# A change to a kernel

A Trainium2 kernel in Tile. Each change is traced through the code before it is run; then its result is given, and at the end why.

## The inputs

From the reference program:

~~~python
D_MODEL = 1024
BATCH = 1
SEQ = 2048
DEPTH = 2
N_META = 16
BLOCK = 128
META_PAD = BLOCK - N_META
HEAD_DIM = 64
ROPE_THETA = 10000.0
NORM_EPS = 1e-6
NEG_INF = -1e30
SWA_HEADS = D_MODEL // (2 * HEAD_DIM)
SWA_KV_HEADS = SWA_HEADS // 4
SWA_GROUP = SWA_HEADS // SWA_KV_HEADS
SWA_WINDOW = 128
SWA_WIDTH = SWA_HEADS * HEAD_DIM
SWA_KV_WIDTH = SWA_KV_HEADS * HEAD_DIM
CONV_CHANNELS = D_MODEL // 2
CONV_WIDTH = 31
CONV_LN_EPS = 1e-5
SB_HEADS = D_MODEL // HEAD_DIM
SB_WIDTH = SB_HEADS * HEAD_DIM
AB_SPLITS = (SWA_WIDTH, SWA_KV_WIDTH, SWA_KV_WIDTH, SWA_WIDTH, 2 * CONV_CHANNELS, CONV_CHANNELS)
AB_IN = sum(AB_SPLITS)
AB_MIX = SWA_WIDTH + CONV_CHANNELS
SB_SPLITS = (SB_WIDTH, SB_WIDTH, SB_WIDTH, SB_WIDTH)
SB_IN = sum(SB_SPLITS)
N_EVEN = (DEPTH + 1) // 2
N_ODD = DEPTH // 2
kernel_name = "hybrid_swa_conformer_stickbreaking_trunk"
_drawn_inputs = setup_inputs
def setup_inputs(seed: int = 0) -> dict:
    key = jax.random.key(seed)
    ks = jax.random.split(key, 16)
    f32 = jnp.float32
    nrm = lambda k, s: jax.random.normal(k, s, dtype=f32)
    return {
        "x": nrm(ks[0], (BATCH, SEQ, D_MODEL)),
        "meta_tokens": nrm(ks[1], (N_META, D_MODEL)),
        "ab_pre_norm": 1.0 + 0.05 * nrm(ks[2], (N_EVEN, D_MODEL)),
        "ab_w_in": nrm(ks[3], (N_EVEN, D_MODEL, AB_IN)) * D_MODEL ** -0.5,
        "ab_sinks": nrm(ks[4], (N_EVEN, SWA_HEADS)),
        "ab_conv_w": nrm(ks[5], (N_EVEN, CONV_WIDTH, CONV_CHANNELS)) * CONV_WIDTH ** -0.5,
        "ab_conv_b": 0.02 * nrm(ks[6], (N_EVEN, CONV_CHANNELS)),
        "ab_conv_ln_g": 1.0 + 0.05 * nrm(ks[7], (N_EVEN, CONV_CHANNELS)),
        "ab_conv_ln_b": 0.02 * nrm(ks[8], (N_EVEN, CONV_CHANNELS)),
        "ab_w_pw2": nrm(ks[9], (N_EVEN, CONV_CHANNELS, CONV_CHANNELS)) * CONV_CHANNELS ** -0.5,
        "ab_w_out": nrm(ks[10], (N_EVEN, AB_MIX, D_MODEL)) * AB_MIX ** -0.5,
        "ab_post_norm": 1.0 + 0.05 * nrm(ks[11], (N_EVEN, D_MODEL)),
        "sb_pre_norm": 1.0 + 0.05 * nrm(ks[12], (N_ODD, D_MODEL)),
        "sb_w_in": nrm(ks[13], (N_ODD, D_MODEL, SB_IN)) * D_MODEL ** -0.5,
        "sb_w_out": nrm(ks[14], (N_ODD, SB_WIDTH, D_MODEL)) * SB_WIDTH ** -0.5,
        "sb_post_norm": 1.0 + 0.05 * nrm(ks[15], (N_ODD, D_MODEL)),
    }
def setup_inputs(seed=0):
    import zlib
    import numpy as np
    out = dict(_drawn_inputs(seed))
    spreads = {}
    factors = {'ab_sinks': 8.0, 'ab_conv_ln_b': 3.337}
    for name, (base, spread) in spreads.items():
        noise = np.random.default_rng([zlib.crc32(name.encode()), seed]).standard_normal(out[name].shape)
        drawn = base * np.exp(spread * noise) if base else spread * noise
        out[name] = __import__('jax').numpy.asarray(drawn.astype(out[name].dtype))
    for name, factor in factors.items():
        out[name] = (out[name] * factor).astype(out[name].dtype)
    return out
~~~

## The kernel

This version passes the check below. Parts that the changes do not touch are left out, as marked.

~~~python
from contextlib import ExitStack, nullcontext
from itertools import cycle
import numpy as np
import concourse.bass as bass
import concourse.tile as tile
from concourse import mybir
from concourse.masks import make_identity
F32 = mybir.dt.float32
F32R = mybir.dt.float32r
I32 = mybir.dt.int32
AF = mybir.ActivationFunctionType
ALU = mybir.AluOpType
PSUM = bass.MemoryType.PSUM
DRAM = bass.MemoryType.DRAM
P = 128
D = 1024
KB = D // P
SEQ = 2048
NM = 16
T = SEQ + NM
HD = 64
NT = SEQ // P
HALF = 32
CW = 31
NQ = 4
NPR = 8
NB0 = 22
SBH = 16
LAG = 3
NE = 6
PRE0 = 1
PRE1 = 3
HTAGS = (("raw", "wh", "wl", "wh", "wl"), ("raw", "wh", "wl", "wh", "wl"))
HP = 0
LW = 600.0
EB = 3
NEPS = 1e-6
LEPS = 1e-5
NEG = -1e30
MAGIC = 0x5F3759DF
SUBS = [[(0, 272), (272, 384), (656, 384)], [(1040, 512), (1552, 512)]]
def tok0(t):
    return 0 if t == 0 else NM + (t - 1) * P
def toks(t):
    return NM if t == 0 else P
def interleave_min(main, fill):
    interleave(fill, main)
def interleave(main, fill):
    tm = sum(w for w, _ in main) or 1.0
    tf = sum(w for w, _ in fill)
    m = f = 0.0
    fill = list(fill)
    i = 0
    for w, fn in main:
        fn()
        m += w
        while i < len(fill) and f + fill[i][0] * 0.5 <= m / tm * tf:
            f += fill[i][0]
            fill[i][1]()
# ... lines 60 to 62 left out
class Trunk:
    def __init__(self, tc, a):
        self.tc, self.nc, self.a = tc, tc.nc, a
    def rsqrt(self, pool, out, src, scale, eps, n, eng=None):
        nc = self.nc
        e = eng or nc.vector
        m = pool.tile([P, n], F32, tag="rs_m", name="rs_m")
        t = pool.tile([P, n], F32, tag="rs_t", name="rs_t")
        e.tensor_scalar(m, src, scale, eps, ALU.mult, ALU.add)
        nc.vector.tensor_scalar(out.bitcast(I32), m.bitcast(I32), -0.5, float(MAGIC), ALU.mult, ALU.add)
        for _ in range(3):
            e.tensor_tensor(t, out, out, ALU.mult)
            if e is nc.vector:
                e.scalar_tensor_tensor(t, t, -0.5, m, ALU.mult, ALU.mult)
                e.scalar_tensor_tensor(out, t, 1.5, out, ALU.add, ALU.mult)
            else:
                e.tensor_tensor(t, t, m, ALU.mult)
                e.tensor_scalar(t, t, -0.5, 1.5, ALU.mult, ALU.add)
                e.tensor_tensor(out, out, t, ALU.mult)
    def split(self, hi, lo, src):
        self.nc.gpsimd.tensor_scalar(hi, src, 1.0, 0.0, ALU.mult, ALU.add)
        self.nc.vector.tensor_tensor(lo, src, hi, ALU.subtract)
    def mv(self, out, src):
        self.nc.sync.dma_start(out.bitcast(F32), src.bitcast(F32))
    def mm3(self, out, sh, sl, mh, ml, first, last):
        mm = self.nc.tensor.matmul
        mm(out, sh, mh, start=first, stop=False)
        mm(out, sh, ml, start=False, stop=False)
        mm(out, sl, mh, start=False, stop=last)
    def dram(self, name, shape, dt):
        if name not in self.drams:
            self.drams[name] = self.dp.tile(shape, dt, name=name)
        return self.drams[name]
    def bcast(self, pool, src, name):
        t = pool.tile([P, D], F32, name=name)
        self.nc.sync.dma_start(t, src.partition_broadcast(P))
        return t
    def hsrc(self, t):
        return self.a["meta"] if t == 0 else self.a["x"][(t - 1) * P : t * P, :]
    def pool(self, stack, name, bufs, **k):
        return stack.enter_context(self.tc.tile_pool(name=name, bufs=bufs, reuse_waits="tile", **k))
    def consts(self, ctx):
        cp = self.pool(ctx, "cp", 1, side="left")
        self.ident = cp.tile([P, P], F32, name="ident")
        make_identity(self.nc, self.ident)
        self.h1 = self.dram("h1", [T, D], F32)
        self.hT1 = self.dram("hT1", [P, KB, T], F32)
        self.pj, self.pz, self.pt, self.pav = (self.pool(ctx, n, b, space=PSUM) for n, b in (("pj", 2), ("pz", 3), ("pt", 2), ("pav", 1)))
    def bank(self, which, name):
        pool = getattr(self, which)
        return pool.tile([P, 512], F32, tag=which, name=name)
    def transpose_to(self, xs, n, hi, lo=None):
        nc = self.nc
        for g in range(2):
            pt = self.bank("pz", "tp").rearrange("p (k q) -> p k q", k=4)
            for k in range(4):
                kk = 4 * g + k
                nc.tensor.transpose(pt[:, k, :n], xs[:n, kk * P : kk * P + P], self.ident[:n, :n])
            nc.scalar.copy(hi[:, 4 * g : 4 * g + 4], pt[:, :, :n])
            if lo is not None:
                nc.vector.tensor_tensor(lo[:, 4 * g : 4 * g + 4], pt[:, :, :n], hi[:, 4 * g : 4 * g + 4], ALU.subtract)
    def layer0(self, after=None):
        tc, nc, a = self.tc, self.nc, self.a
        HALO = CW - 1
# ... lines 127 to 134 left out
        wsl = self.dram("wsl", [NB0, P, KB, P], F32R)
        left, right = ExitStack(), ExitStack()
        c0, w2, w3 = (self.pool(left, n, b, side="left") for n, b in (("c0", 1), ("w2", 2), ("w3", 3)))
        masks = []
        for i, n in ((0, NM), (1, NM + P), (2, NM + 2 * P)):
            m = c0.tile([P, n], F32, name=f"mask{i}")
            masks.append(m)
        cv = c0.tile([P, 3, 4], F32, name="cv")
        nsink = c0.tile([P, 8], F32, name="nsink")
        zv = c0.tile([P, 4, P], F32, name="zv")
        pwd = [self.dram(f"pw{i}d", [2, P, KB, P], F32R) for i in "hl"]
        pww = self.pool(left, "pww", 2, side="left")
        big = self.pool(right, "hT", 2, side="right")
        early = right.enter_context(ExitStack())
        s1c, s1, s3 = (self.pool(early, n, b, side="right") for n, b in (("s1c", 1), ("s1", 2), ("s3", 3)))
        gpre = self.bcast(s1c, a["pre0"], "gpre")
        cw = s1c.tile([P, 4, CW], F32, name="cw")
        uh = s1c.tile([P, 4, HALO], F32, name="uh")
        def chunk(c):
            t_lo, t_hi = (0, 5) if c == 0 else (1 + 4 * c, 5 + 4 * c)
            tiles = list(range(t_lo, t_hi))
            return tiles, tok0(t_lo), sum(toks(t) for t in tiles)
        hts = {}
        wo = []
        def wout_half():
            wo.append([big.tile([P, KB, 528], F32R, tag=f"hT{i}", name=f"wo{i}").rearrange("p a b -> p (a b)")[:, : 4 * D].rearrange("p (k d) -> p k d", k=4) for i in "hl"])
        def wout_part(pool, tag, k, hi):
            raw = pool.tile([P, D], F32, tag=tag, name="rawo0")
            nc.sync.dma_start(raw, a["w_out0"][:, k])
            h, l = (w[:, k % 4] for w in wo[k // 4])
            hi(h, raw)
            nc.vector.tensor_tensor(l, raw, h, ALU.subtract)
        def prep(c, t, eng=nc.gpsimd):
            tiles, base, TC = chunk(c)
            if c not in hts:
                hts[c] = tuple(big.tile([P, KB, 528], F32R, tag=f"hT{i}", name=f"hT{i}") for i in "hl")
            hTh, hTl = hts[c]
            n, o = toks(t), tok0(t) - base
            ss = s1.tile([P, 1], F32, tag="ss", name="ss")
            rstd = s1.tile([P, 1], F32, tag="rstd", name="rstd")
            xt = s1.tile([P, D], F32, tag="xt", name="xt")
            nc.sync.dma_start(xt[:n], self.hsrc(t))
            xs = s3.tile([P, D], F32, tag="xs", name="xs")
            if n < P:
                nc.vector.memset(ss, 1.0)
            nc.scalar.activation(xs[:n], xt[:n], AF.Square, accum_out=ss[:n])
            self.rsqrt(s1, rstd, ss, 1.0 / D, NEPS, 1, eng)
            nc.vector.scalar_tensor_tensor(xs[:n], xt[:n], rstd[:n], gpre[:n], ALU.mult, ALU.mult)
            self.transpose_to(xs, n, hTh[:, :, o : o + n], hTl[:, :, o : o + n])
        def stage1(c):
            tiles, base, TC = chunk(c)
            subs = [(0, 272), (272, 256)] if c == 0 else [(0, 512)]
            bg = []
            steps = []
            st = {}
            def run_bg(n):
                for _ in range(min(n, len(bg))):
                    bg.pop(0)()
            def start():
                st["ctab"] = ctab = s1c.tile([P, 528], F32, tag="ctab", name="ctab")
                st["stab"] = stab = s1c.tile([P, 528], F32, tag="stab", name="stab")
                nc.sync.dma_start(ctab[:, :TC], a["ctab"][:, base : base + TC])
                nc.sync.dma_start(stab[:, :TC], a["stab"][:, base : base + TC])
                st["h"], st["l"] = hts.pop(c)
            steps.append((0.0, start))
            def proj(m, evac):
                wh = pww.tile([P, KB, P], F32R, tag="wh", name="wh")
                wl = pww.tile([P, KB, P], F32R, tag="wl", name="wl")
                if c == 0:
                    raw = s3.tile([P, KB, P], F32, tag="xs", name="raw")
                    nc.sync.dma_start(raw, a["w_in0"][m])
                    self.split(wh, wl, raw)
                    self.mv(wsh[m], wh)
                    self.mv(wsl[m], wl)
                else:
                    self.mv(wh, wsh[m])
                    self.mv(wl, wsl[m])
                for s0, sn in subs:
                    ps = self.bank("pj", "pj")
                    for k in range(KB):
                        self.mm3(ps[:, :sn], wh[:, k], wl[:, k], st["h"][:, k, s0 : s0 + sn], st["l"][:, k, s0 : s0 + sn], k == 0, k == KB - 1)
                    evac(ps[:, :sn], s0, sn)
            def conv(j, u, y):
                def first():
                    nc.vector.tensor_scalar(y[:, :TC], u[:, :TC], cw[:, j, 0:1], cv[:, 0, j : j + 1], ALU.mult, ALU.add)
                def tap(w):
                    return lambda: nc.vector.scalar_tensor_tensor(y[:, :TC], u[:, w : w + TC], cw[:, j, w : w + 1], y[:, :TC], ALU.mult, ALU.add)
                bg.append(first)
                bg.extend(tap(w) for w in range(1, CW))
                bg.append(lambda: nc.sync.dma_start(yd[j, :, base : base + TC], y[:, :TC]))
            def glu_b(j):
                sg = s1.tile([P, 528], F32, tag="sg", name="sg")
                st["sg"] = sg
                proj(14 + j, lambda ps, s0, sn: nc.scalar.activation(sg[:, s0 : s0 + sn], ps, AF.Sigmoid))
                run_bg(CB)
            def glu_a(j):
                sg = st["sg"]
                u = s1.tile([P, HALO + 528], F32, tag="u", name="u")
                y = s1.tile([P, 528], F32, tag="y", name="y")
                nc.gpsimd.tensor_scalar(u[:, :HALO], uh[:, j], 1.0, 0.0, ALU.mult, ALU.add)
                proj(10 + j, lambda ps, s0, sn: nc.vector.tensor_tensor(u[:, HALO + s0 : HALO + s0 + sn], ps, sg[:, s0 : s0 + sn], ALU.mult))
                nc.gpsimd.tensor_scalar(uh[:, j], u[:, TC : TC + HALO], 1.0, 0.0, ALU.mult, ALU.add)
                conv(j, u, y)
                run_bg(CB)
            def rope(m, dst):
                qr = s1.tile([P, 528], F32, tag="qr", name="qr")
                qs = s1.tile([P, 528], F32, tag="qs", name="qs")
                proj(m, lambda ps, s0, sn: nc.scalar.copy(qr[:, s0 : s0 + sn], ps))
                for b in range(4):
                    nc.sync.dma_start(qs[b * 32 : b * 32 + 32, :TC], qr[(b ^ 1) * 32 : (b ^ 1) * 32 + 32, :TC])
                nc.vector.tensor_tensor(qr[:, :TC], qr[:, :TC], st["ctab"][:, :TC], ALU.mult)
                nc.vector.tensor_tensor(qs[:, :TC], qs[:, :TC], st["stab"][:, :TC], ALU.mult)
                nc.vector.tensor_tensor(qr[:, :TC], qr[:, :TC], qs[:, :TC], ALU.add)
                nc.sync.dma_start(dst, qr[:, :TC])
                run_bg(CB)
            def vproj():
                vr = s1.tile([P, 528], F32, tag="qr", name="vr")
                proj(5, lambda ps, s0, sn: nc.scalar.copy(vr[:, s0 : s0 + sn], ps))
                for t in tiles:
                    n, o = toks(t), tok0(t) - base
                    pt = self.bank("pt", "pt_v")
                    nc.tensor.transpose(pt[:n, :P], vr[:, o : o + n], self.ident)
                    vt = s1.tile([P, P], F32, tag="vt", name="vt")
                    nc.scalar.copy(vt[:n], pt[:n, :P])
                    nc.sync.dma_start(vd[:n, t], vt[:n])
                if c == 0:
                    for r in range(4):
                        for kv in range(2):
                            hh = 2 * r + kv
                            nc.sync.dma_start(zv[hh * NM : hh * NM + NM, r, kv * HD : kv * HD + HD], vd[:NM, 0, kv * HD : kv * HD + HD])
                run_bg(CB)
            def gate(dst, m, j):
                gt = s1.tile([P, 528], F32, tag="qs", name="gt")
                def ev_g(ps, s0, sn):
                    sg = s1.tile([P, 528], F32, tag="sg", name="sg")
                    nc.scalar.activation(sg[:, :sn], ps, AF.Sigmoid)
                    nc.vector.tensor_tensor(gt[:, s0 : s0 + sn], ps, sg[:, :sn], ALU.mult)
                proj(m + j, ev_g)
                nc.sync.dma_start(dst[j, :, base : base + TC], gt[:, :TC])
                run_bg(CB)
            M = lambda fn, *x: steps.append((1.0, lambda: fn(*x)))
            q = lambda r: M(rope, r, qd[r, :, base : base + TC])
            glu = lambda j: (M(glu_b, j), M(glu_a, j))
            glu(0)
            M(rope, 4, kd[:, base : base + TC])
            M(vproj)
            q(0)
            glu(1)
            q(1)
            q(2)
            q(3)
            glu(2)
            for j in range(3):
                M(gate, gad, 6, j)
            glu(3)
            M(gate, gad, 6, 3)
            nxt = chunk(c + 1)[0] if c + 1 < NQ else []
            for j in range(4):
                M(gate, gbd, 18, j)
            for i, t in zip((19, 15, 11, 7), nxt[::-1]):
                steps.insert(i, (0.0, lambda t=t: prep(c + 1, t)))
            if c == NQ - 1:
                steps.insert(7, (0.0, wout_half))
                for k in range(4):
                    steps.insert(9 + 4 * k, (0.0, lambda k=k: wout_part(s3, "xs", k, lambda h, r: nc.gpsimd.tensor_scalar(h, r, 1.0, 0.0, ALU.mult, ALU.add))))
            steps.append((0.0, lambda: run_bg(len(bg))))
            return steps
        def swa(t):
            n, o = toks(t), tok0(t)
            kind = min(t, 2)
            nk = (NM, NM + P, NM + 2 * P)[kind]
            nb = kind
            S = {}
            def scores():
                S["qT"] = qT = w2.tile([P, 4, P], F32, tag="qT", name="qT")
                nc.sync.dma_start(qT[:, :, :n], qd[:, :, o : o + n].rearrange("r p t -> p r t"))
                S["ga"] = ga = w2.tile([P, 4, P], F32, tag="ga", name="ga")
                nc.sync.dma_start(ga[:, :, :n], gad[:, :, o : o + n].rearrange("r p t -> p r t"))
                kT = w2.tile([P, NM + 2 * P], F32, tag="kT", name="kT")
# ... lines 314 to 318 left out
                if nb:
                    S["vt"] = vt = w2.tile([P, 2, P], F32, tag="vt0", name="vt0")
                    nc.sync.dma_start(vt[:, :nb], vd[:, t - nb + 1 : t + 1])
                S["mx"] = mx = w2.tile([P, 8], F32, tag="mx", name="mx")
                S["p"] = p = w2.tile([P, 8, NM + 2 * P], F32, tag="p", name="p")
                for hh in range(8):
                    r, kv = hh // 2, hh % 2
                    ps = self.bank("pz", "s")
                    nc.tensor.matmul(ps[:n, :nk], qT[kv * HD : kv * HD + HD, r, :n], kT[kv * HD : kv * HD + HD, :nk], start=True, stop=True)
                    nc.vector.tensor_tensor_reduce(p[:n, hh, :nk], ps[:n, :nk], masks[kind][:n], 1.0, NEG, ALU.add, ALU.max, mx[:n, hh : hh + 1])
            def soft():
                p, mx = S["p"], S["mx"]
                l = w2.tile([P, 8], F32, tag="l", name="l")
                nm = w2.tile([P, 8], F32, tag="nm", name="nm")
                es = w2.tile([P, 8], F32, tag="es", name="es")
                nc.vector.scalar_tensor_tensor(nm[:n], mx[:n], -0.125, nsink[:n], ALU.mult, ALU.min)
                nc.vector.tensor_tensor(es[:n], nm[:n], nsink[:n], ALU.subtract)
                nc.scalar.activation(es[:n], es[:n], AF.Exp)
                for hh in range(8):
                    nc.scalar.activation(p[:n, hh, :nk], p[:n, hh, :nk], AF.Exp, bias=nm[:n, hh : hh + 1], scale=0.125, accum_out=l[:n, hh : hh + 1])
                nc.vector.tensor_tensor(l[:n], l[:n], es[:n], ALU.add)
                nc.vector.reciprocal(l[:n], l[:n])
                S["pmc"] = pmc = w2.tile([P, 8, NM], F32, tag="pmc", name="pmc")
                for hh in range(8):
                    nc.gpsimd.tensor_scalar(p[:n, hh, :nk], p[:n, hh, :nk], l[:n, hh : hh + 1], None, ALU.mult)
                nc.gpsimd.tensor_scalar(pmc[:n], p[:n, :, :NM], 1.0, 0.0, ALU.mult, ALU.add)
            def values():
                p, pmc = S["p"], S["pmc"]
                pt = self.bank("pt", "pt_m")
                pm = w2.tile([P, P], F32, tag="pm", name="pm")
                nc.tensor.transpose(pt[:, :n], pmc[:n].rearrange("p a b -> p (a b)"), self.ident[:n, :n])
                nc.scalar.copy(pm[:, :n], pt[:, :n])
                av = self.bank("pav", "av")
                for r in range(4):
                    nc.tensor.matmul(av[:, r * n : r * n + n], zv[:, r], pm[:, :n], start=(r == 0), stop=not nb, skip_group_check=True)
                for bi in range(nb):
                    co = NM + bi * P
                    pTs = []
                    for kv in range(2):
# ... lines 358 to 360 left out
                        pT = w2.tile([P, 512], F32, tag="pT", name="pT")
                        nc.scalar.copy(pT, pt)
                        pTs.append(pT)
                    for kv in range(2):
                        nc.tensor.matmul(av[kv * HD : kv * HD + HD], S["vt"][:, bi, kv * HD : kv * HD + HD], pTs[kv], start=False, stop=(bi == nb - 1), skip_group_check=True)
                mt = w2.tile([P, 4, P], F32, tag="mt", name="mt", bufs=1)
# ... lines 367 to 369 left out
        def cbranch(ut):
            b0 = tok0(ut[0])
            N = sum(toks(t) for t in ut)
            S = {}
            def stats():
                yl = w2.tile([P, 4, 272], F32, tag="yl", name="yl", bufs=1)
                nc.sync.dma_start(yl[:, :, :N], yd[:, :, b0 : b0 + N].rearrange("r p t -> p r t"))
                mv = w2.tile([P, 3, 2], F32, tag="mv", name="mv")
                nc.vector.memset(mv, 1.0)
                S["yns"] = yns = []
                for i, t in enumerate(ut):
                    n, o = toks(t), tok0(t) - b0
                    pt = self.bank("pt", "pt_y")
                    for j in range(4):
                        nc.tensor.transpose(pt[:n, j * P : j * P + P], yl[:, j, o : o + n], self.ident)
                    st = w2.tile([P, 6], F32, tag="bst", name="bst")
                    nc.vector.bn_stats(st[:n], pt[:n])
                    nc.vector.bn_aggr(mv[:n, i], st[:n])
                    yn = w3.tile([P, 512], F32, tag="yn", name="yn")
                    nc.scalar.copy(yn[:n], pt[:n])
                    yns.append(yn)
                cr = w2.tile([P, 3], F32, tag="cr", name="cr")
                self.rsqrt(w2, cr, mv[:, :, 1], 1.0, LEPS, 3, nc.gpsimd)
                for i, t in enumerate(ut):
                    n = toks(t)
                    nc.vector.tensor_scalar(yns[i][:n], yns[i][:n], mv[:n, i, 0:1], cr[:n, i : i + 1], ALU.subtract, ALU.mult)
            def act():
                yns = S["yns"]
                S["ch"] = ch = w2.tile([P, 4, 272], F32R, tag="ch", name="ch", bufs=1)
                S["cl"] = cl = w2.tile([P, 4, 272], F32R, tag="cl", name="cl", bufs=1)
                for j in range(4):
                    pt = self.bank("pt", "pt_c")
                    for i, t in enumerate(ut):
                        n, o = toks(t), tok0(t) - b0
                        nc.tensor.transpose(pt[:, o : o + n], yns[i][:n, j * P : j * P + P], self.ident[:n, :n])
                    sg = w2.tile([P, 272], F32, tag="csg", name="csg")
                    tt = w2.tile([P, 272], F32, tag="ctt", name="ctt")
                    nc.scalar.activation(sg[:, :N], pt[:, :N], AF.Sigmoid, bias=cv[:, 2, j : j + 1], scale=cv[:, 1, j : j + 1])
                    nc.scalar.activation(tt[:, :N], pt[:, :N], AF.Identity, bias=cv[:, 2, j : j + 1], scale=cv[:, 1, j : j + 1])
                    nc.vector.tensor_tensor(tt[:, :N], tt[:, :N], sg[:, :N], ALU.mult)
                    nc.scalar.copy(ch[:, j, :N], tt[:, :N])
                    nc.vector.tensor_tensor(cl[:, j, :N], tt[:, :N], ch[:, j, :N], ALU.subtract)
            def pw():
                ch, cl = S["ch"], S["cl"]
                gb = w2.tile([P, 4, 272], F32, tag="gb", name="gb", bufs=1)
                nc.sync.dma_start(gb[:, :, :N], gbd[:, :, b0 : b0 + N].rearrange("r p t -> p r t"))
                for m in range(4):
                    if m % 2 == 0:
                        wh = pww.tile([P, KB, P], F32R, tag="wh", name="pwh")
                        wl = pww.tile([P, KB, P], F32R, tag="wl", name="pwl")
                        self.mv(wh, pwd[0][m // 2])
                        self.mv(wl, pwd[1][m // 2])
                    ps = self.bank("pj", "pw")
                    for k in range(4):
                        kk = 4 * (m % 2) + k
                        self.mm3(ps[:, :N], wh[:, kk], wl[:, kk], ch[:, k, :N], cl[:, k, :N], k == 0, k == 3)
                    tt = w2.tile([P, 272], F32, tag="ctt", name="mc")
                    nc.vector.tensor_tensor(tt[:, :N], ps[:, :N], gb[:, m, :N], ALU.mult)
                    nc.sync.dma_start(md[4 + m, :, b0 : b0 + N], tt[:, :N])
            return stats, act, pw
        pend = []
        def stage2(c, flush=False):
            tiles, _, _ = chunk(c)
            k = len(tiles) - 2
            sw = [swa(t) for t in tiles]
            units = {k - 1: tiles[:k], len(tiles) - 1: tiles[k:]}
            seq = [sw[0][0]]
            marks = {}
            for i in range(len(tiles)):
                seq.append(sw[i][1])
                if i + 1 < len(tiles):
                    seq.append(sw[i + 1][0])
                seq.append(sw[i][2])
                if i in units:
                    marks[len(seq) - 1] = units[i]
            steps = []
            for i, fn in enumerate(seq):
                steps.append((1.0, fn))
                for p in pend:
                    p[0] -= 1
                while pend and pend[0][0] <= 0:
                    steps.append((1.0, pend.pop(0)[1]))
                if i in marks:
                    f = cbranch(marks[i])
                    pend.extend([[1, f[0]], [3, f[1]], [5, f[2]]])
            if flush:
                steps.extend((1.0, p[1]) for p in pend)
                pend.clear()
            return steps
        CB = 6
        for t in chunk(0)[0]:
            prep(0, t, nc.vector)
        s = stage1(0)
        for i, n in ((0, NM), (1, NM + P), (2, NM + 2 * P)):
            nc.sync.dma_start(masks[i], a[f"mask{i}"])
        nc.sync.dma_start(cv, a["cv"])
        nc.sync.dma_start(nsink, a["sinks"].partition_broadcast(P))
        nc.vector.tensor_scalar(nsink, nsink, -1.0, None, ALU.mult)
        nc.gpsimd.memset(zv, 0.0)
        nc.gpsimd.memset(uh, 0.0)
        nc.sync.dma_start(cw, a["cw"])
        for w, f in s:
            f()
        for m in range(2):
            raw = s3.tile([P, KB, P], F32, tag="xs", name="rawp")
            nc.sync.dma_start(raw, a["w_pw2"][m])
            wh = pww.tile([P, KB, P], F32R, tag="wh", name="pwh")
            wl = pww.tile([P, KB, P], F32R, tag="wl", name="pwl")
            self.split(wh, wl, raw)
            self.mv(pwd[0][m], wh)
            self.mv(pwd[1][m], wl)
        for c in range(NQ - 1):
            interleave(stage1(c + 1), stage2(c))
        early.close()
        b1, b2 = self.pool(right, "b1", 1, side="right"), self.pool(right, "b2", 2, side="right")
        gpost = self.bcast(b1, a["post0"], "gpost")
        gpre1 = self.bcast(b1, a["pre1"], "gpre1")
        wout_half()
        for k in range(4, KB):
            wout_part(b2, "bx", k, nc.scalar.copy)
        def outp(t):
            n, o = toks(t), tok0(t)
            S = {}
            def mm(nh):
                if nh == 0:
                    mi = b1.tile([P, KB, P], F32, tag="mi", name="mi")
                    nc.sync.dma_start(mi[:, :, :n], md[:, :, o : o + n].rearrange("k p t -> p k t"))
                    S["mh"] = mh = b2.tile([P, KB, P], F32R, tag="hh", name="mh")
                    S["ml"] = ml = b2.tile([P, KB, P], F32R, tag="hl", name="ml")
                    nc.scalar.copy(mh[:, :, :n], mi[:, :, :n])
                    nc.vector.tensor_tensor(ml[:, :, :n], mi[:, :, :n], mh[:, :, :n], ALU.subtract)
                    S["yt"] = b2.tile([P, D], F32, tag="yt", name="yt")
                mh, ml = S["mh"], S["ml"]
                w = slice(nh * 512, nh * 512 + 512)
                ps = self.bank("pj", "po")
                for k in range(KB):
                    self.mm3(ps[:n], mh[:, k, :n], ml[:, k, :n], wo[k // 4][0][:, k % 4, w], wo[k // 4][1][:, k % 4, w], k == 0, k == KB - 1)
                nc.scalar.copy(S["yt"][:n, w], ps[:n])
            def post():
                yt = S["yt"]
                xt = b2.tile([P, D], F32, tag="bx", name="bx")
                nc.sync.dma_start(xt[:n], self.hsrc(t))
                ss = b2.tile([P, 2], F32, tag="ss", name="ss")
                if n < P:
                    nc.vector.memset(ss, 1.0)
                rstd = b2.tile([P, 2], F32, tag="rstd", name="rstd")
                xs = b2.tile([P, D], F32, tag="xs", name="xs")
                nc.scalar.activation(xs[:n], yt[:n], AF.Square, accum_out=ss[:n, 0:1])
                self.rsqrt(b2, rstd[:, 0:1], ss[:, 0:1], 1.0 / D, NEPS, 1)
                nc.vector.scalar_tensor_tensor(yt[:n], yt[:n], rstd[:n, 0:1], gpost[:n], ALU.mult, ALU.mult)
                nc.vector.tensor_tensor(xt[:n], xt[:n], yt[:n], ALU.add)
                nc.sync.dma_start(self.h1[o : o + n, :], xt[:n])
                nc.scalar.activation(xs[:n], xt[:n], AF.Square, accum_out=ss[:n, 1:2])
                self.rsqrt(b2, rstd[:, 1:2], ss[:, 1:2], 1.0 / D, NEPS, 1)
                nc.vector.scalar_tensor_tensor(xs[:n], xt[:n], rstd[:n, 1:2], gpre1[:n], ALU.mult, ALU.mult)
                S["xs"] = xs
            def fin():
                ho = b1.tile([P, KB, P], F32, tag="ho", name="ho")
                self.transpose_to(S["xs"], n, ho[:, :, :n])
                nc.sync.dma_start(self.hT1[:, :, o : o + n], ho[:, :, :n])
            return mm, post, fin
        steps = []
        ops = [outp(t) for t in range(chunk(NQ - 1)[0][-1] + 1)]
        for t in range(len(ops) + 2):
            if t < len(ops):
                steps.append((1.0, lambda t=t: ops[t][0](0)))
            if t > 1:
                steps.append((0.0, ops[t - 2][2]))
            if t < len(ops):
                steps.append((1.0, lambda t=t: ops[t][0](1)))
            if 0 < t <= len(ops):
                steps.append((0.0, ops[t - 1][1]))
        n_early = 4 * max(0, len(ops) - NE)
        interleave(stage2(NQ - 1, True), steps[:n_early])
        left.close()
        if after:
            interleave(steps[n_early:-3], after(b2, ("hh", "hl")))
            steps[-2][1]()
            for n, i in ((PRE0, -3), (PRE1, -1)):
                for _ in range(n):
                    self.first.pop(0)[1]()
                steps[i][1]()
        else:
            interleave(steps[n_early:], [])
        right.close()
    def layer1_pools(self):
        self.l1 = ExitStack()
        self.hb = self.pool(self.l1, "hT1", 1, side="left")
        self.lw = self.pool(self.l1, "lw", 2, side="left")
    def load_half(self, hf):
        s0 = (0, NM + 8 * P)[hf]
        th = self.hb.tile([P, KB, NM + 8 * P], F32R, tag="th", name="th")
        tl = self.hb.tile([P, KB, NM + 8 * P], F32R, tag="tl", name="tl")
        steps = []
        tags = cycle(HTAGS[hf])
        def piece(c0, cn, k0, k1):
            tag = next(tags)
            raw = self.lw.tile([P, D], F32, tag=tag, name="hraw", bufs=1 if tag == "raw" else 2)
            r = raw[:, : (k1 - k0) * cn].rearrange("p (k c) -> p k c", k=k1 - k0)
            self.nc.sync.dma_start(r, self.hT1[:, k0:k1, c0 : c0 + cn])
            w = slice(c0 - s0, c0 - s0 + cn)
            self.split(th[:, k0:k1, w], tl[:, k0:k1, w], r)
        for c0, cn in SUBS[hf]:
            kn = D // cn
            for k0 in range(0, KB, kn):
                steps.append((1.0, lambda c0=c0, cn=cn, k0=k0, k1=min(KB, k0 + kn): piece(c0, cn, k0, k1)))
        return (th, tl, s0), steps
    def behind(self):
        g = self.gates
        return self.tc.issue_after(g[-1 - LAG]) if len(g) > LAG else nullcontext()
    def ev(self, i, dt=F32):
        pool, tags, n, bufs = self.evs
        return pool.tile([P, n], dt, tag=tags[i], name=f"ev{i}", bufs=bufs)
    def after0(self, pool, tags):
# ... lines 584 to 594 left out
        def proj(p, hf):
            steps = []
            W = {}
            def wload(m):
                raw = lw.tile([P, KB, P], F32, tag="raw", name="raw1", bufs=1)
                nc.sync.dma_start(raw, self.a["w_in1"][m])
                wh = lw.tile([P, KB, P], F32R, tag="wh", name="wh1")
                wl = lw.tile([P, KB, P], F32R, tag="wl", name="wl1")
                self.split(wh, wl, raw)
                return wh, wl
            def unit(m, c0, n, evac):
                def go():
                    th, tl, h0 = H[hf]
                    if m not in W:
                        W[m] = wload(m)
                    wh, wl = W[m]
                    ps = self.bank("pj", "pj1")
                    s = slice(c0 - h0, c0 - h0 + n)
                    with self.behind():
                        for k in range(KB):
                            self.mm3(ps[:, :n], wh[:, k], wl[:, k], th[:, k, s], tl[:, k, s], k == 0, k == KB - 1)
                    with self.tc.high_priority(offset=HP):
                        evac(ps[:, :n], c0, n)
                steps.append((float(n), go))
            def ev_split(dst):
                def ev(ps, c0, n):
                    hi = self.ev(0, F32R)
                    lo = self.ev(1, F32R)
                    nc.scalar.copy(hi[:, :n], ps)
                    nc.vector.tensor_tensor(lo[:, :n], ps, hi[:, :n], ALU.subtract)
                    self.mv(dst[0][p, :, c0 : c0 + n], hi[:, :n])
                    self.mv(dst[1][p, :, c0 : c0 + n], lo[:, :n])
                return ev
            def ev_v(ps, c0, n):
                vr = self.ev(0)
                nc.scalar.copy(vr[:, :n], ps)
                vo = self.ev(1).rearrange("p (a b) -> p a b", b=P)
                t0 = 0 if c0 == 0 else 1 + (c0 - NM) // P
                ts_ = [t for t in range(t0, NT + 1) if tok0(t) < c0 + n]
                for i, t in enumerate(ts_):
                    o, m = tok0(t) - c0, toks(t)
                    pt = self.bank("pt", "ptv1")
                    nc.tensor.transpose(pt[:m, :P], vr[:, o : o + m], self.ident)
                    nc.scalar.copy(vo[:m, i], pt[:m, :P])
                if t0 == 0:
                    nc.sync.dma_start(vd[p, :NM, 0], vo[:NM, 0])
                    nc.sync.dma_start(vd[p, :, 1 : len(ts_)], vo[:, 1 : len(ts_)])
                else:
                    nc.sync.dma_start(vd[p, :, t0 : t0 + len(ts_)], vo[:, : len(ts_)])
            def ev_g(ps, c0, n):
                sg = self.ev(0)
                gt = self.ev(1)
                nc.scalar.activation(sg[:, :n], ps, AF.Sigmoid)
                nc.vector.tensor_tensor(gt[:, :n], ps, sg[:, :n], ALU.mult)
                nc.sync.dma_start(gd[p, :, c0 : c0 + n], gt[:, :n])
            for m, ev in ((8 + p, ev_split(kd)), (p, ev_split(qd)), (16 + p, ev_v), (24 + p, ev_g)):
                for c0, n in SUBS[hf]:
                    unit(m, c0, n, ev)
            return steps
# ... lines 654 to 656 left out
    def layer1(self):
# ... lines 658 to 661 left out
        c1, w2, w3, w4 = (self.pool(self.l1, n, b, side="right") for n, b in (("c1", 1), ("r2", 2), ("r3", 3), ("r4", 4)))
        zvm = [c1.tile([P, 4, P], F32, name=f"zvm{i}") for i in range(2)]
# ... lines 664 to 668 left out
        def attn(p, hf):
            steps = []
            S = {}
            nt = 8 * (hf + 1)
            zv = zvm[p % 2]
            def start():
                S["k"] = ks = []
                n = NM + nt * P
                for h in range(2):
                    kst = w4.tile([P, T], F32R, tag="kst", name="kst")
                    for i in range(2):
                        self.mv(kst[i * HD : i * HD + HD, :n], kd[i][p, h * HD : h * HD + HD, :n])
                    ks.append(kst)
                S["v"] = vt = w2.tile([P, NT, P], F32, tag="vt1", name="vt1")
                nc.sync.dma_start(vt[:, :nt], vd[p, :, 1 : nt + 1])
                for j in range(4):
                    for h in range(2):
                        r = (2 * j + h) * NM
                        nc.sync.dma_start(zv[r : r + NM, j, h * HD : h * HD + HD], vd[p, :NM, 0, h * HD : h * HD + HD])
            def group(g):
                q0 = NM + g * 4 * P
                S["g"] = gt = w2.tile([P, 512], F32, tag="g1", name="g1")
                nc.sync.dma_start(gt, gd[p, :, q0 : q0 + 512])
                S["av"] = self.bank("pav", "av1")
                S["am"] = w2.tile([P, 4, 2, NM], F32, tag="am", name="am")
                S["started"] = [False, False]
# ... lines 695 to 708 left out
            def qload(m):
                q0 = NM + m * 2 * P
                S["q"] = qs = []
                for h in range(2):
                    for i in range(2):
                        qt = w2.tile([P, 256], F32R, tag=f"q{h}{i}", name="qt")
                        for j in range(2):
                            self.mv(qt[j * HD : j * HD + HD], qd[i][p, h * HD : h * HD + HD, q0 : q0 + 256])
                        qs.append(qt)
            def pair_steps(m):
                es = edges(2 * m + 2)
                steps.append((0.0, lambda: qload(m)))
                carry = c1.tile([P, 4], F32, tag="carry", name="carry", bufs=2)
                qc0 = (2 * m % 4) * P
                def chunk(ei):
# ... lines 724 to 730 left out
                    for h in range(2):
                        for x in range(2):
# ... lines 733 to 739 left out
                            om = w3.tile([P, 512], F32, tag="om", name="om")
                            be = w2.tile([P, 512], F32, tag=f"be{h}{x}", name="be")
                            P_ = w3.tile([P, 513], F32, tag="S", name="S")
# ... lines 743 to 757 left out
                    for c in range(0, b1 - b0, 2):
                        cw = min(2, b1 - b0 - c)
                        aTs = []
                        for h in range(2):
# ... lines 762 to 770 left out
                            aT = w4.tile([P, 512], F32, tag="aT", name="aT")
# ... lines 772 to 786 left out
            def finish(g):
                av = S["av"]
                pt = self.bank("pt", "ptm")
                nc.tensor.transpose(pt[:, :P], S["am"].rearrange("p a b c -> p (a b c)"), self.ident)
                amT = w2.tile([P, P], F32, tag="amT", name="amT")
                nc.scalar.copy(amT, pt[:, :P])
                for j in range(4):
                    nc.tensor.matmul(av[:, j * P : j * P + P], zv[:, j], amT, start=False, stop=(j == 3), skip_group_check=True)
                og = c1.tile([P, 512], F32, tag="og", name="og")
                nc.vector.tensor_tensor(og, av, S["g"], ALU.mult)
                nc.sync.dma_start(od[p, :, g * 512 : g * 512 + 512], og)
# ... lines 798 to 804 left out
        O = {}
        def out_load():
            O["h"] = woh = self.hb.tile([P, KB, D], F32R, tag="th", name="woh")
            O["l"] = wol = self.hb.tile([P, KB, D], F32R, tag="tl", name="wol")
            for k in range(KB):
                raw = lw.tile([P, D], F32, tag="raw", name="rawo", bufs=1)
                nc.sync.dma_start(raw, a["w_out1"][:, k])
                self.split(woh[:, k], wol[:, k], raw)
        def outp(t):
            S = {}
            def mm(nh):
                if nh == 0:
                    o = lw.tile([P, NPR, P], F32, tag="raw", name="o1", bufs=1)
                    nc.sync.dma_start(o, od[:, :, t * P : t * P + P].rearrange("a p t -> p a t"))
                    S["h"] = oh = lw.tile([P, NPR, P], F32R, tag="wh", name="oh")
                    S["l"] = ol = lw.tile([P, NPR, P], F32R, tag="wl", name="ol")
                    self.split(oh, ol, o)
                    S["y"] = w4.tile([P, 2, D], F32, tag="kst", name="hy")
# ... lines 823 to 828 left out
            def post():
                ht, yt = S["y"][:, 0], S["y"][:, 1]
                ss = w2.tile([P, 1], F32, tag="ss", name="ss1")
                rstd = w2.tile([P, 1], F32, tag="rstd", name="rstd1")
                xs = w2.tile([P, D], F32, tag="vt1", name="xs1")
                nc.scalar.activation(xs, yt, AF.Square, accum_out=ss)
                self.rsqrt(w2, rstd, ss, 1.0 / D, NEPS, 1)
                nc.vector.scalar_tensor_tensor(yt, yt, rstd, gpost, ALU.mult, ALU.mult)
                nc.vector.tensor_tensor(xs, ht, yt, ALU.add)
                nc.sync.dma_start(a["out"][t * P : t * P + P, :], xs)
            return [(512.0, lambda: mm(0)), (512.0, lambda: mm(1)), (0.0, post)]
        def load1():
            H[1], steps = self.load_half(1)
            return [(LW, f) for _, f in steps]
# ... lines 843 to 863 left out
def _lay(inputs):
# ... lines 865 to 889 left out
    out["ctab"] = c(np.tile(cos, (4, 1)))
    out["stab"] = c(np.tile(np.concatenate([-sin, sin]), (2, 1)))
# ... lines 892 to 898 left out
def trunk(tc, a):
    with ExitStack() as ctx:
        t = Trunk(tc, a)
        t.drams = {}
        t.dp = ctx.enter_context(tc.tile_pool(name="dp", bufs=1, space=DRAM))
        t.consts(ctx)
        t.layer0(t.after0)
        t.layer1()
def kernel(**inputs):
    import concourse.bacc as bacc
    from concourse.bass_utils import run_bass_kernel_spmd
    arrays = _lay(inputs)
    nc = bacc.Bacc("TRN2", target_bir_lowering=False, num_devices=1)
    a = {n: nc.dram_tensor(f"in_{n}", v.shape, mybir.dt.from_np(v.dtype), kind="ExternalInput").ap() for n, v in arrays.items()}
    a["out"] = nc.dram_tensor("out_0", (SEQ, D), F32, kind="ExternalOutput").ap()
    with tile.TileContext(nc, schedule_with_timeline_sim=True) as tc:
        trunk(tc, a)
    r = run_bass_kernel_spmd(nc, [{f"in_{n}": v for n, v in arrays.items()}], core_ids=[0])
    return r.results[0]["out_0"].reshape(1, SEQ, D)
~~~

## The check

Each version is built for the chip and then run in the instruction-level simulator with its race detector on. The run must end, and the outputs must be finite and agree with the reference within bounds. A version can fail by a data race, a semaphore race, a deadlock, NaN or inf, wrong values, a read of memory that it has not written, or a refusal by the build. The simulator fills memory that was never written with NaN and refuses most reads of bytes that still belong to an earlier tile. Tile gives a tile its slot at its first write; tiles of one tag take their slots in the order in which the code first writes them, while other ready work may be reordered; a deadlock over slots is found when the kernel is built.

## Change 1, to the kernel above

~~~diff
--- before.py
+++ after.py
@@ -147,7 +147,7 @@
         big = self.pool(right, "hT", 2, side="right")
         early = right.enter_context(ExitStack())
         s1c, s1, s3 = (self.pool(early, n, b, side="right") for n, b in (("s1c", 1), ("s1", 2), ("s3", 3)))
-        gpre = self.bcast(s1c, a["pre0"], "gpre")
+        gpre = s1c.tile([P, D], F32, name="gpre")
         cw = s1c.tile([P, 4, CW], F32, name="cw")
         uh = s1c.tile([P, 4, HALO], F32, name="uh")
         def chunk(c):
@@ -164,23 +164,33 @@
             h, l = (w[:, k % 4] for w in wo[k // 4])
             hi(h, raw)
             nc.vector.tensor_tensor(l, raw, h, ALU.subtract)
-        def prep(c, t, eng=nc.gpsimd):
+        def prep(c, ts_, eng=nc.gpsimd, xts=None):
             tiles, base, TC = chunk(c)
             if c not in hts:
                 hts[c] = tuple(big.tile([P, KB, 528], F32R, tag=f"hT{i}", name=f"hT{i}") for i in "hl")
             hTh, hTl = hts[c]
-            n, o = toks(t), tok0(t) - base
-            ss = s1.tile([P, 1], F32, tag="ss", name="ss")
-            rstd = s1.tile([P, 1], F32, tag="rstd", name="rstd")
-            xt = s1.tile([P, D], F32, tag="xt", name="xt")
-            nc.sync.dma_start(xt[:n], self.hsrc(t))
-            xs = s3.tile([P, D], F32, tag="xs", name="xs")
-            if n < P:
+            m = len(ts_)
+            ss = s1.tile([P, m], F32, tag=f"ss{m}", name="ss")
+            rstd = s1.tile([P, m], F32, tag=f"rstd{m}", name="rstd")
+            xts = xts or [s1.tile([P, D], F32, tag="xt", name="xt") for _ in ts_]
+            if any(toks(t) < P for t in ts_):
                 nc.vector.memset(ss, 1.0)
-            nc.scalar.activation(xs[:n], xt[:n], AF.Square, accum_out=ss[:n])
-            self.rsqrt(s1, rstd, ss, 1.0 / D, NEPS, 1, eng)
-            nc.vector.scalar_tensor_tensor(xs[:n], xt[:n], rstd[:n], gpre[:n], ALU.mult, ALU.mult)
-            self.transpose_to(xs, n, hTh[:, :, o : o + n], hTl[:, :, o : o + n])
+            for t, xt in zip(ts_, xts):
+                nc.sync.dma_start(xt[: toks(t)], self.hsrc(t))
+            if c == 0 and ts_[0] == 0:
+                nc.sync.dma_start(gpre, a["pre0"].partition_broadcast(P))
+            xss = []
+            for i, (t, xt) in enumerate(zip(ts_, xts)):
+                n = toks(t)
+                xs = s3.tile([P, D], F32, tag="xs", name="xs")
+                nc.scalar.activation(xs[:n], xt[:n], AF.Square, accum_out=ss[:n, i : i + 1])
+                xss.append(xs)
+            self.rsqrt(s1, rstd, ss, 1.0 / D, NEPS, m, eng)
+            for i, (t, xt, xs) in enumerate(zip(ts_, xts, xss)):
+                n, o = toks(t), tok0(t) - base
+                nc.vector.scalar_tensor_tensor(xs[:n], xt[:n], rstd[:n, i : i + 1], gpre[:n], ALU.mult, ALU.mult)
+                self.transpose_to(xs, n, hTh[:, :, o : o + n], hTl[:, :, o : o + n])
+        rtags = cycle(("yl", "gb", "ch", "cl"))
         def stage1(c):
             tiles, base, TC = chunk(c)
             subs = [(0, 272), (272, 256)] if c == 0 else [(0, 512)]
@@ -191,19 +201,24 @@
                 for _ in range(min(n, len(bg))):
                     bg.pop(0)()
             def start():
+                st["h"], st["l"] = hts.pop(c)
+                if c == 0:
+                    nc.sync.dma_start(cw, a["cw"])
+                    nc.sync.dma_start(cv, a["cv"])
+            def tabs():
                 st["ctab"] = ctab = s1c.tile([P, 528], F32, tag="ctab", name="ctab")
                 st["stab"] = stab = s1c.tile([P, 528], F32, tag="stab", name="stab")
                 nc.sync.dma_start(ctab[:, :TC], a["ctab"][:, base : base + TC])
                 nc.sync.dma_start(stab[:, :TC], a["stab"][:, base : base + TC])
-                st["h"], st["l"] = hts.pop(c)
             steps.append((0.0, start))
             def proj(m, evac):
                 wh = pww.tile([P, KB, P], F32R, tag="wh", name="wh")
                 wl = pww.tile([P, KB, P], F32R, tag="wl", name="wl")
                 if c == 0:
-                    raw = s3.tile([P, KB, P], F32, tag="xs", name="raw")
+                    raw = w2.tile([P, KB, P], F32, tag=next(rtags), name="raw", bufs=1)
                     nc.sync.dma_start(raw, a["w_in0"][m])
-                    self.split(wh, wl, raw)
+                    nc.scalar.copy(wh, raw)
+                    nc.gpsimd.tensor_tensor(wl, raw, wh, ALU.subtract)
                     self.mv(wsh[m], wh)
                     self.mv(wsl[m], wl)
                 else:
@@ -276,6 +291,7 @@
             q = lambda r: M(rope, r, qd[r, :, base : base + TC])
             glu = lambda j: (M(glu_b, j), M(glu_a, j))
             glu(0)
+            steps.append((0.0, tabs))
             M(rope, 4, kd[:, base : base + TC])
             M(vproj)
             q(0)
@@ -291,8 +307,8 @@
             nxt = chunk(c + 1)[0] if c + 1 < NQ else []
             for j in range(4):
                 M(gate, gbd, 18, j)
-            for i, t in zip((19, 15, 11, 7), nxt[::-1]):
-                steps.insert(i, (0.0, lambda t=t: prep(c + 1, t)))
+            for i, t in zip((20, 16, 12, 8), nxt[::-1]):
+                steps.insert(i, (0.0, lambda t=t: prep(c + 1, [t])))
             if c == NQ - 1:
                 steps.insert(7, (0.0, wout_half))
                 for k in range(4):
@@ -457,17 +473,19 @@
                 pend.clear()
             return steps
         CB = 6
-        for t in chunk(0)[0]:
-            prep(0, t, nc.vector)
+        nc.gpsimd.memset(uh, 0.0)
+        xp = [w2.tile([P, 2, D], F32, tag="p", name="xp") for _ in range(2)]
+        xm = s1.tile([P, D], F32, tag="xt", name="xt")
+        prep(0, [0, 1, 2], nc.vector, [xm, xp[0][:, 0], xp[0][:, 1]])
+        prep(0, [3, 4], nc.vector, [xp[1][:, 0], xp[1][:, 1]])
+        def s2_consts():
+            for m, src in zip(masks, ("mask0", "mask1", "mask2")):
+                nc.sync.dma_start(m, a[src])
+            nc.sync.dma_start(nsink, a["sinks"].partition_broadcast(P))
+            nc.vector.tensor_scalar(nsink, nsink, -1.0, None, ALU.mult)
+            nc.gpsimd.memset(zv, 0.0)
         s = stage1(0)
-        for i, n in ((0, NM), (1, NM + P), (2, NM + 2 * P)):
-            nc.sync.dma_start(masks[i], a[f"mask{i}"])
-        nc.sync.dma_start(cv, a["cv"])
-        nc.sync.dma_start(nsink, a["sinks"].partition_broadcast(P))
-        nc.vector.tensor_scalar(nsink, nsink, -1.0, None, ALU.mult)
-        nc.gpsimd.memset(zv, 0.0)
-        nc.gpsimd.memset(uh, 0.0)
-        nc.sync.dma_start(cw, a["cw"])
+        s.insert(5, (0.0, s2_consts))
         for w, f in s:
             f()
         for m in range(2):
~~~

### Trace

1. Hunks in diff order.
- `gpre` becomes a bare `s1c.tile([P, D])`, filled later.
- `prep` takes a list `ts_` and optional `xts`. It uses tags `ss{m}`, `rstd{m}`, `xt`, `xs` and one `rsqrt` of width m.
- `rtags` cycles over four `w2` tags.
- `start` now pops `hts` and, for c == 0, loads `cw` and `cv`. The tables move to `tabs`.
- `proj` at c == 0 takes `raw` from `w2` with `bufs=1`, and splits by ScalarE copy plus GpSimd subtract.
- `tabs` is appended after `glu(0)`.
- The prep insert indices become 20, 16, 12, 8.
- The prologue gets `xp` in tag `p`, `xm` in tag `xt`, two batched preps, and `s2_consts` inserted at index 5.

2. `gpre`. Is it written before its first read? The first call is `prep(0, [0, 1, 2], ...)`, so `c == 0 and ts_[0] == 0` holds. The DMA from `a["pre0"].partition_broadcast(P)` is traced ahead of every `scalar_tensor_tensor` that reads `gpre[:n]`. It fills [128, 1024] with the source and form of the former `bcast`. Later calls read the same tile, which nothing rewrites. Closed by that DMA line.

3. Batch [0, 1, 2], m = 3. `xm[:16]` receives meta, and `xp[0][:, 0]` and `xp[0][:, 1]` receive x rows 0-127 and 128-255. `hsrc(1)` is x[0:128] and `hsrc(2)` is x[128:256], as needed.
Are all of the 128 × 3 values that `rsqrt` reads in `ss` written? `any(toks(t) < P)` is true through t = 0, so `nc.vector.memset(ss, 1.0)` covers everything. `accum_out` then replaces rows 0-15 of column 0 and all rows of columns 1 and 2. An accumulator output that added to its old value would have made the former full tiles add to unwritten bytes, as they had no memset; so it overwrites. The memset is traced before the activations on the same tile, so Tile orders the two engines. `rstd[:n, i : i + 1]` selects the matching column.

4. Batch [3, 4], m = 2. There is no memset, but both tiles have 128 rows, so columns 0 and 1 are fully written by `accum_out`. Single-tile calls `[t]` for chunks 1-3 have t ≥ 5, n = 128 and m = 1, and are also full. Tags `ss3`, `ss2`, `ss1` keep each width apart. `rs_m` and `rs_t` share slots sized to the widest, 12 bytes before padding.

5. Slots in prep: can batching starve a pool? Batch one holds three `xs` tiles until `rsqrt`, which needs all three squares. `s3` has three buffers, so the third square gets a slot with no release needed. Batch two's first `xs` waits for the first batch's `xs` to finish its transposes, which depend only on batch one. `xp[0]` and `xp[1]` take the two `p` slots and `xm` one of two `xt` slots. The `raw` tiles of `proj` no longer take `xs`. The `hT` pair is first written by the transposes of batch one, and both batches of chunk 0 share it through `hts[0]`. No cycle arises.

6. Tag `p` as staging. `xp` is 2 × 1024 × 4 = 8192 bytes against 8 × 272 × 4 = 8704 for `p`, so the slot size holds. The tiles `p` of `scores` are first written in `stage2(0)`, traced after all reads of `xp`. Release tracking orders reuse.

7. `raw` from `w2`. `next(rtags)` gives yl, gb, ch, cl, yl and so on over 22 projections: `proj` 0 gets yl, 4 gets yl again, 21 gets gb. Each `raw` is 4096 bytes in a 4352-byte slot. The users in `cbranch` all state `bufs=1`, matching. `proj` 4 waits for the copy and subtract of `proj` 0, which need only their own `wh`/`wl` slots; those were claimed earlier in order. For c ≥ 1 the branch is not taken, so the `yl`, `gb`, `ch`, `cl` tiles of stage 2 never alternate with `raw`. They read only `:N` columns that they wrote.

8. New split: is each operand legal? `nc.scalar.copy(wh, raw)` writes F32R in SBUF, the same form as `hi` in `transpose_to`. `nc.gpsimd.tensor_tensor(wl, raw, wh, ALU.subtract)` has all three operands in SBUF, not PSUM, so the GpSimd limit is not met. The wh producer is ScalarE, and Tile gives the wait. The low part remains raw minus the rounded high part, so `mm3` gets the same decomposition. The later `mv` to `wsh[m]`/`wsl[m]` follows both. The Trainium skill does not say how GpSimd rounds to F32R; `split` already has GpSimd write an F32R tile, though with another instruction, so a small doubt remains.

9. Step list of stage 1: 0 start, 1 glu_b0, 2 glu_a0, 3 tabs, 4 rope 4, 5 vproj, 6 q0, 7-8 glu 1, 9-11 q1 to q3, 12-13 glu 2, 14-16 gates, 17-18 glu 3, 19 gate, 20-23 gbd gates. Does any table reader run before `tabs`? `glu_b` and `glu_a` use no table; the first `st["ctab"]` read is in rope at 4. Chunk c + 1's table write into the single buffer waits for chunk c's ropes, traced earlier. Closed by the position of the append.

10. Prep inserts at 20, 16, 12, 8 in descending order put tile 4 of `nxt` at the last and tile 1 at 8, so none displaces another. All four preps precede the next chunk's `start`, which pops `hts`. In chunk 3, `nxt` is empty. `wout_half` goes to 7, and the first `wout_part` to 9, then 13, 17, 21. `wout_half` only makes the tiles; the first `wout_part` writes them and so claims the `hT` slots used by chunk 2, whose projections were traced before. `wo` exists before index 9. Closed.

11. `s2_consts` at index 5. The chunk 0 prep inserts sit at 8 and above, so index 5 is still `vproj`. The constants therefore run before it. Does `zv` keep its meta values? `nc.gpsimd.memset(zv, 0.0)` is traced first, then `vproj` DMAs the blocks from `vd`; the overlap is ordered as a write after write. Had the insertion been at 6, zeros would have erased them; 5 is right. Outside `s2_consts`, masks and `nsink` are first read in `stage2(0)`. The `zip` pairs mask0 to mask2 with `masks[0..2]`.

12. `cw` and `cv` are loaded in `start`, ahead of the taps in `glu_a(0)`, which read `cw[:, j, ...]` and `cv[:, 0, ...]`. The `uh` memset is traced before everything, and `glu_a(0)` reads `uh[:, j]` later. Both close.

13. Space while `early` is open, from printed tiles, in bytes per partition: cp 512, c0 3872, w2 60352, w3 6144, pww 16384, hT 67584, s1c 9312, s1 30848, s3 12288, in all 207296 before. Tags `ss1..3` and `rstd1..3` at two 32-byte slots each replace two tags: +256, giving 207552 against about 212,800. The slack is about 5,250. Allocations in the left-out lines of `scores` and `values` are not seen, but they are unchanged and already fit; only 256 bytes are new.

14. PSUM use in `transpose_to` is unchanged: `pz`, three buffers, two banks per tile processed. No new group or sharing of banks occurs. VectorE inputs in `scalar_tensor_tensor` all start at partition 0, so no quadrant mismatch arises.

15. Weighing. No fault follows from any step. The riskiest new access is `zv`, whose clearing moved into the step list; `s.insert(5, (0.0, s2_consts))` puts it before `vproj`. Next come the three simultaneous `xs` tiles, matched by three buffers. The remaining doubt is the small space growth and the F32R output of the GpSimd subtract. The forecast is that the version passes.

Verdict before the run: it passes the check (chance of passing: 90 in 100).

### Result

The version passed the check.

## Why change 1 passed

A near version read memory that it had not written, or went out of bounds:

~~~text
RuntimeError: Attempt to read data for sbuf tensor cv_100 (id: 10) accessed memory that's uninitialized
~~~

From that version to this one:

~~~diff
--- before.py
+++ after.py
@@ -205,4 +205,5 @@
                 if c == 0:
                     nc.sync.dma_start(cw, a["cw"])
+                    nc.sync.dma_start(cv, a["cv"])
             def tabs():
                 st["ctab"] = ctab = s1c.tile([P, 528], F32, tag="ctab", name="ctab")
@@ -307,5 +308,5 @@
             for j in range(4):
                 M(gate, gbd, 18, j)
-            for i, t in zip((19, 15, 11, 7), nxt[::-1]):
+            for i, t in zip((20, 16, 12, 8), nxt[::-1]):
                 steps.insert(i, (0.0, lambda t=t: prep(c + 1, [t])))
             if c == NQ - 1:
@@ -481,5 +482,4 @@
             for m, src in zip(masks, ("mask0", "mask1", "mask2")):
                 nc.sync.dma_start(m, a[src])
-            nc.sync.dma_start(cv, a["cv"])
             nc.sync.dma_start(nsink, a["sinks"].partition_broadcast(P))
             nc.vector.tensor_scalar(nsink, nsink, -1.0, None, ALU.mult)
~~~

The easiest place to break was the late loading of constants. `conv` queues `first`, which reads `cv[:, 0, j : j + 1]` with `cw[:, j, 0:1]`. `glu_a(0)` then calls `run_bg(CB)` with `CB = 6`, so `first` and five taps are traced at step 2 of chunk 0. `s2_consts` runs only at index 5. A constant that a step before index 5 reads therefore cannot sit there, although the other columns of `cv`, `cv[:, 1]` and `cv[:, 2]`, are first needed in `act`.

The passing version has `nc.sync.dma_start(cv, a["cv"])` beside the `cw` load in `start`, at step 0, before the first reader. The near version had that line inside `s2_consts`, so `first` was traced ahead of any write of `cv`. Its message names `cv_100` and uninitialized memory, which fits `first` as the reader; the message does not name the instruction, so this is likely. The rule, from the code and the message, is that Tile orders a reader only behind writes traced before it.

The other moved constants keep their order. `tabs` precedes the first `rope`, and `nc.gpsimd.memset(zv, 0.0)` precedes the `vproj` copies into `zv`.

On a chip. No chip run of this version is shown, and a pass in the simulator leaves that open.

The trace in hindsight. The forecast was right. Step 12 decided it: it places the `cv` load in `start` ahead of the read in `glu_a(0)`. The last step ranked `zv` as the riskiest access, while the near version broke on `cv`; `zv` is sound as step 11 says. Recounted: the step list of 24 entries before the inserts, the 22 projections, the 8192 bytes against 8704, and 207296 + 256 = 207552 with about 5,250 left all hold. Step 13 rested on left-out lines for part of the space, and the result settles that the build fits. Step 8 left a doubt over the GpSimd subtract into `F32R`; the result settles it for the build and the simulator only.

To carry over. When constant loads are moved from a prologue into a step list, find the earliest reader of each constant, including work queued in closures such as `bg` and run by an earlier step. A constant read by both stages must be loaded before the first stage's reader.
